# Transformer block: attention, window pooling, gated merge and convolutional feed-forward

A Trainium2 kernel in raw Bass, and a series of changes to it. Each change is traced through the code, then its result is given.

The kernel runs as phases (`PH_U` to `PH_DOWN`) of loop bodies, each with two or four groups that multiply 512 weight columns. The sync engine loads four weight tiles at a time into one of four `raw` slots; the scalar engine copies each two-tile chunk to `w_hi`, the vector engine subtracts to get `w_lo`, and the tensor engine multiplies, with `raw_full`, `hi_ready`, `half_used` and `chunk_used` ordering these steps over four chunk slots. Groups alternate between PSUM banks 0 to 3 and 4 to 7, and `halves` and `sums` add the two column halves and raise `sum_ready`. In `PH_GATE` the attention and pooling steps for one head are hooked between chunks and use the banks that the current group does not accumulate in. Every engine issues its stream in order, so each hook's place fixes what its engine has issued before it waits.

## The inputs

The reference program's inputs, by name, type and shape:

~~~text
x: float32 [1, 256, 2048]
c: float32 [1, 2048]
w_ada: float32 [1, 2048, 12288]
b_ada: float32 [1, 12288]
norm_mix_g: float32 [1, 2048]
w_in: float32 [1, 2048, 4096]
q_norm_g: float32 [1, 128]
k_norm_g: float32 [1, 128]
w_pool_grp: float32 [1, 4, 256, 256]
pool_scale: float32 [1, 1024]
w_attn_br: float32 [1, 1024, 2048]
w_pool_br: float32 [1, 1024, 2048]
w_gate: float32 [1, 2048, 4096]
b_gate: float32 [1, 4096]
w_o: float32 [1, 2048, 2048]
norm_ffn_g: float32 [1, 2048]
w_up: float32 [1, 2048, 11264]
conv_w: float32 [1, 3, 11264]
conv_b: float32 [1, 11264]
w_down: float32 [1, 5632, 2048]
~~~

## The kernel

This version passes the check below. Parts that the changes do not touch are left out, as marked.

~~~python
from contextlib import ExitStack
import concourse.bass as bass
import numpy as np
from concourse import mybir
F32 = mybir.dt.float32
F32R = mybir.dt.float32r
ALU = mybir.AluOpType
ACT = mybir.ActivationFunctionType
AX = mybir.AxisListType
P = 128
SEQ = 256
D = 2048
DT = D // P
HEADS = 8
HD = 128
POOL_WINDOWS = (2, 4, 8, 16)
PT = 1024 // P
FF = 5632
FT = FF // P
EPS = 1e-6
NEG = -1e30
SCALE = float(HD) ** -0.5
COLS = 512
GT = COLS // P
LOAD_T = 4
CHUNK_T = 2
RAW_SLOTS = 4
CHUNK_SLOTS = 4
PAD = max(POOL_WINDOWS)
QW = P + SEQ
FF2T = 2 * FT
PBLOCK_ROWS = [128, 58, FF2T, FF2T, FF2T, FF2T]
PBLOCK_COL = [sum(PBLOCK_ROWS[:n]) for n in range(7)]
PC_C, PC_GMIX, PC_BADA = 0, 16, 32
PC_GFFN, PC_PSCALE, PC_BGATE, PC_QG, PC_KG = 128, 144, 152, 184, 185
PC_CONV = PBLOCK_COL[2:6]
ADA_SH1, ADA_SC1, ADA_G1, ADA_SH2, ADA_SC2, ADA_G2 = 0, 4, 8, 12, 16, 20
class Phase:
    def __init__(self, before, bodies, loads, ada, lead=2, groups=2):
        self.loads, self.ada, self.lead, self.groups = loads, ada, lead, groups
        self.chunks = loads * LOAD_T // CHUNK_T
        self.body_loads = groups * loads + LOAD_T * ada
        self.body_chunks = groups * self.chunks
        self.load0 = before.load_end if before else 8 * 4
        self.chunk0 = before.chunk_end if before else 0
        self.group0 = before.group_end if before else 0
        self.ada0 = before.ada_end if before else 8
        self.load_end = self.load0 + bodies * self.body_loads
        self.chunk_end = self.chunk0 + bodies * self.body_chunks
        self.group_end = self.group0 + bodies * groups
        self.ada_end = self.ada0 + bodies * ada
    def group(self, it, g):
        return it * self.groups + (self.group0 + g)
    def chunk(self, it, g, c):
        return it * self.body_chunks + (self.chunk0 + g * self.chunks + c)
    def chunk_slot(self, g, c):
        return (g * self.chunks + c) % CHUNK_SLOTS
    def order(self, g):
        seq = [("main", m) for m in range(self.loads)]
        n = self.lead
        if self.ada == 1 and self.groups == 4:
            seq = seq[:2] + [("ada", g)] + seq[2:]
        elif self.ada == 1:
            seq = seq[:n] + [("ada", 2 * g)] + seq[n:n + 1] + [("ada", 2 * g + 1)] + seq[n + 1:]
        if self.ada == 2:
            seq = seq[:n] + [("ada", 0), ("ada", 1)] + seq[n:n + 1] + [("ada", 2), ("ada", 3)] + seq[n + 1:]
        return seq
    def pos(self, g, kind, n):
        return self.body_loads // self.groups * g + self.order(g).index((kind, n))
    def ada_before(self, it, g):
        return it * self.ada + (self.ada0 + (g if self.ada == 2 else 0))
    def reduces(self, g):
        return self.ada == 2 or (self.ada == 1 and g == self.groups - 1)
    def load(self, it, pos):
        return it * self.body_loads + (self.load0 + pos)
    def slot(self, it, pos):
        if isinstance(it, int):
            return self.load(it, pos) % RAW_SLOTS
        assert self.load0 % RAW_SLOTS == 0 and self.body_loads % RAW_SLOTS == 0
        return pos % RAW_SLOTS
    def landed(self, it, pos):
        if isinstance(it, int):
            return 16 * (self.load(it, pos) // RAW_SLOTS + 1)
        return it * (16 * self.body_loads // RAW_SLOTS) + 16 * ((self.load0 + pos) // RAW_SLOTS + 1)
    def used(self, it, pos, half):
        return it * (2 * self.body_loads) + (2 * (self.load0 + pos) + half)
PH_U = Phase(None, 1, 4, 1)
PH_QK = Phase(PH_U, 2, 4, 1)
PH_V = Phase(PH_QK, 1, 4, 1)
PH_GATE = Phase(PH_V, 4, 4, 1)
PH_BR = Phase(PH_GATE, 2, 2, 1, groups=4)
PH_WO = Phase(PH_BR, 2, 4, 1, lead=3)
PH_UP = Phase(PH_WO, 11, 4, 0)
PH_DOWN = Phase(PH_UP, 2, 11, 2, lead=3)
class Tally:
    def __init__(self, sem):
        self.sem, self.n, self.extra = sem, 0, None
    def inc(self, instruction):
        instruction.then_inc(self.sem, 1)
        self.n += 1
    def value(self):
        return self.n if self.extra is None else self.extra + self.n
    def enter(self, it, per, first=0):
        self.start, self.per = self.n, per
        self.extra = it * per + (-first * per)
    def leave(self, count):
        assert self.n - self.start == self.per, (self.n - self.start, self.per)
        self.n = self.start + count * self.per
        self.extra = None
def build_block(nc, x, c, w_ada, b_ada, norm_mix_g, w_in, q_norm_g, k_norm_g, w_pool_grp,
# ... lines 111 to 113 left out
    with ctx:
        cursor = [nc.sbuf_base + (-nc.sbuf_base) % 64]
        def at(name, shape, dt, offset):
            return nc.alloc_sbuf_tensor_at(name, shape, dt, offset=offset)
# ... lines 118 to 122 left out
        def sem(name):
            return ctx.enter_context(nc.semaphore(name))
# ... lines 125 to 143 left out
        def early(name, shape, offset, dt=F32):
            assert offset + int(np.prod(shape[1:])) * 4 <= FT * 2 * SEQ * 4
            return at(name, shape, dt, big + offset)
# ... lines 147 to 187 left out
        psum = ctx.enter_context(nc.psum_tensor("psum", [P, 8, 512], F32))
# ... lines 189 to 229 left out
        def tiles(w):
            return w.rearrange("(t p) n -> p t n", p=P)
        def rows(w, t0, col):
            return tiles(w)[:, t0:t0 + LOAD_T, bass.ds(col, COLS)]
        def flat(w):
            return w.rearrange("(t p) -> t p", p=P)
        block = ctx.enter_context(nc.Block())
        @block.sync
        def _(sp):
            def load(src, it, ph, pos):
                slot = ph.slot(it, pos)
                sp.wait_ge(half_used, ph.used(it, pos - RAW_SLOTS, 2))
                sp.dma_start(raw[:, slot, :, :], src).then_inc(raw_full[slot], 16)
# ... lines 243 to 264 left out
            with sp.Fori(0, 4) as it:
                body(PH_GATE, it, [(w_gate[0], it * COLS), (w_gate[0], it * COLS + D)], [it + ADA_SH2])
            with sp.Fori(0, 2) as it:
                body(PH_BR, it, [(w, it * (2 * COLS) + n * COLS) for n in range(2) for w in (w_attn_br[0], w_pool_br[0])],
                     [it + ADA_G1])
            with sp.Fori(0, 2) as it:
                body(PH_WO, it, [(w_o[0], it * (2 * COLS)), (w_o[0], it * (2 * COLS) + COLS)], [it + (ADA_G1 + 2)])
            with sp.Fori(0, 11) as it:
                body(PH_UP, it, [(w_up[0], it * COLS), (w_up[0], it * COLS + FF)], [0])
            for it in range(2):
                body(PH_DOWN, it, [(w_down[0], 2 * it * COLS), (w_down[0], (2 * it + 1) * COLS)],
# ... lines 276 to 279 left out
            def link(ins):
                step.inc(ins)
                pool.wait_ge(pool_step, step.value())
# ... lines 283 to 313 left out
            def stage(h, g):
                nc.gpsimd.tensor_copy(q_st[:, g:g + 1, :], qk[:, bass.ds(h, 1), 0, :])
                nc.gpsimd.tensor_copy(v_st[:, g, :, :], v_tok[:, :, bass.ds(h * HD, HD)]).then_inc(stage_ready, 1)
# ... lines 317 to 339 left out
        def _(act):
            def hi_chunk(ph, it, g, c):
                pos = ph.pos(g, "main", c * CHUNK_T // LOAD_T)
                if not (ph is PH_U and g == 0 and c < CHUNK_SLOTS):
                    act.wait_ge(chunk_used, ph.chunk(it, g, c - CHUNK_SLOTS + 1))
                if c % 2 == 0:
                    act.wait_ge(raw_full[ph.slot(it, pos)], ph.landed(it, pos))
                t0 = (c % 2) * CHUNK_T
                nc.scalar.activation(w_hi[:, ph.chunk_slot(g, c), :, :], raw[:, ph.slot(it, pos), t0:t0 + CHUNK_T, :],
                                     ACT.Copy).then_inc(hi_ready, 1)
            def head(ph, it, g, after=()):
                for c in range(4):
                    hi_chunk(ph, it, g, c)
                    if c in after:
                        after[c]()
            def rest(ph, it, g, after=(), c0=4):
                for c in range(c0, ph.loads * 2):
                    hi_chunk(ph, it, g, c)
                    if c in after:
                        after[c]()
            def halves(ph, it, g, half):
                act.wait_ge(chunk_used, ph.chunk(it, g, ph.chunks))
                if not (ph is PH_U and g == 0):
                    act.wait_ge(sum_ready, ph.group(it, g))
                nc.scalar.activation(half[:, :, :], psum[:, 4 * (g % 2):4 * (g % 2) + GT, SEQ:],
                                     ACT.Copy).then_inc(half_ready, 1)
# ... lines 366 to 397 left out
            with act.Fori(0, 3) as it:
                norm_hi(0, it * GT, GT, ADA_SH1 * GT, t_x)
            head(PH_U, 0, 0)
            norm_hi(0, 3 * GT, GT, ADA_SH1 * GT, t_x)
            scratch = x1_spill.rearrange("p (t n) -> p t n", n=SEQ)
            act.dma_start(scratch, xT[:, :, :]).then_inc(x_spilled, 16)
            rest(PH_U, 0, 0)
            head(PH_U, 0, 1)
            halves(PH_U, 0, 0, half_a)
            rest(PH_U, 0, 1)
            head(PH_QK, 0, 0)
            halves(PH_U, 0, 1, half_a)
            def rope_inputs(head0, which, gain):
# ... lines 411 to 414 left out
            def rope_rms(r, g):
                act.wait_ge(rope_mm, r + 1)
                nc.scalar.activation(root[:, :], bank[4 * (1 - g)][:, SEQ:SEQ + 2 * GT], ACT.Sqrt, bias=eps[:, 0:1],
                                     scale=1.0 / HD).then_inc(rope_root, 1)
            with act.Fori(0, 2) as it:
                rest(PH_QK, it, 0)
                head(PH_QK, it, 1)
                halves(PH_QK, it, 0, half_a)
                act.wait_ge(sum_ready, it * 2 + (PH_QK.group0 + 1))
                rope_inputs(it * GT, 0, PC_QG)
                rest(PH_QK, it, 1, after={5: lambda: rope_rms(it, 1)})
                head(PH_QK, it + 1, 0)
                halves(PH_QK, it, 1, half_a)
                act.wait_ge(rope_out, it + 1)
            def v_half(g):
                act.wait_ge(chunk_used, PH_V.chunk(0, g, PH_V.chunks))
                nc.scalar.activation(v_tok[:, 0, g * COLS:(g + 1) * COLS], bank[4 * g][:, :], ACT.Copy).then_inc(half_ready, 1)
            for g in range(2):
# ... lines 433 to 436 left out
                rope_inputs(g * GT, 1, PC_KG)
                rest(PH_V, 0, g, after={4: lambda: rope_rms(2 + g, g)})
                head(PH_V if g == 0 else PH_GATE, 0, 1 - g)
                v_half(g)
            def exponentials(it, g):
                act.wait_ge(max_ready, it * 2 + (g + 1))
                nc.scalar.activation(probs[:, g, 0:P], probs[:, g, 0:P], ACT.Exp, bias=stat[:, g, 2:3],
                                     scale=SCALE, accum_out=stat[:, g, 4:5])
                nc.scalar.activation(probs[:, g, P:QW], probs[:, g, P:QW], ACT.Exp, bias=stat[:, g, 3:4],
                                     scale=SCALE, accum_out=stat[:, g, 5:6]).then_inc(exp_ready, 1)
            def pool_hi(it, g):
                act.wait_ge(mix_mm, it * 2 + (g + 1))
                o = it * 2 + g
                nc.scalar.activation(poolT[:, bass.ds(o, 1), 0:SEQ], psum[:, 4 * (1 - g) + 3:4 * (1 - g) + 4, 0:SEQ],
                                     ACT.Copy, scale=par[:, bass.ds(o + PC_PSCALE, 1)]).then_inc(mix_hi, 1)
            def probs_turned(it, g):
                act.wait_ge(pt_mm, it * 2 + (g + 1))
                nc.scalar.activation(probsT[:, g, :], bank[4 * (1 - g) + 1][:, 0:QW], ACT.Copy).then_inc(pt_ready, 1)
            def attn_hi(it, g):
                act.wait_ge(o_mm, it * 2 + (g + 1))
                nc.scalar.activation(attnT[:, bass.ds(it * 2 + g, 1), 0:SEQ],
                                     psum[:, 4 * (1 - g) + 2:4 * (1 - g) + 3, 0:SEQ], ACT.Copy).then_inc(o_hi, 1)
            def sigmoids(it, g):
                act.wait_ge(sum_ready, it * 2 + (PH_GATE.group0 + g + 1))
                for ft in range(GT):
                    t = it * GT + (g * DT + ft)
                    nc.scalar.activation(gates[:, bass.ds(t, 1), :], gates[:, bass.ds(t, 1), :], ACT.Sigmoid,
                                         bias=par[:, bass.ds(t + PC_BGATE, 1)]).then_inc(gate_ready, 1)
            with act.Fori(0, 4) as it:
                for g in range(2):
                    wp = w_pool_grp[0].rearrange("g c n -> (g c) n").rearrange("(t p) n -> p t n", p=P)
                    act.dma_start(wp_st[:, g, :, :], wp[:, bass.ds(it * 2, 2), g * P:(g + 1) * P]).then_inc(wp_in[g], 16)
                    rest(PH_GATE, it, g, after={5: lambda: exponentials(it, g), 6: lambda: pool_hi(it, g)})
                    head(PH_GATE, it + g, 1 - g, after={0: lambda: probs_turned(it, g), 2: lambda: attn_hi(it, g)})
                    halves(PH_GATE, it, g, half_a)
                    sigmoids(it, g)
            act.wait_ge(attn_ready, HEADS)
            act.wait_ge(pool_ready, PT)
            act.dma_start(xT[:, :, :], scratch).then_inc(x_back, 16)
            def merged_hi(m):
                act.wait_ge(merge_sum, m + 1)
                nc.scalar.activation(hT[:, m * GT:(m + 1) * GT, 0:SEQ], y_sum[:, :, :], ACT.Copy).then_inc(merge_hi, 1)
            for n in range(8):
                it, g = n // 4, n % 4
                lag = {2: lambda: merged_hi(n // 2 - 1)} if n % 2 == 0 and n else ()
                head(PH_BR, it + (g == 3), (g + 1) % 4, after=lag)
                halves(PH_BR, it, g, half_a)
            merged_hi(3)
            with act.Fori(0, 2) as it:
                for g in range(2):
                    rest(PH_WO, it, g)
                    head(PH_WO, it + g, 1 - g)
                    halves(PH_WO, it, g, half_a)
                    act.wait_ge(x1_ready, it * 2 + (g + 1))
                    act.wait_ge(ss_ready, it * 2 + (g + 1))
                    nc.scalar.activation(sq_x1[:, :, :], xT[:, bass.ds(it * (2 * GT) + g * GT, GT), :],
                                         ACT.Square).then_inc(sq1_ready, 1)
            act.dma_start(scratch, xT[:, :, :]).then_inc(spilled, 16)
            nc.scalar.activation(root[:, 0:1], eps[:, 0:1], ACT.Sqrt)
            act.wait_ge(ss_mm, 1)
            nc.scalar.activation(rs_x[:, 0, :], bank[0][:, 0:SEQ], ACT.Sqrt, bias=eps[:, 0:1], scale=1.0 / D).then_inc(rt_ready, 1)
            norm_hi(DT, 0, DT, ADA_SH2 * GT, t_x1)
            act.wait_ge(spilled, 16)
            def tap2(it, g):
                act.wait_ge(sum_ready, it * 2 + (PH_UP.group0 + g + 1))
                for ft in range(GT):
                    t = it * GT + (g * FT + ft)
                    dst = conv_a if g == 0 else conv_b_
                    nc.scalar.activation(dst[:, ft:ft + 1, :], up_pad[:, ft:ft + 1, 2:], ACT.Identity,
                                         bias=par[:, bass.ds(t + PC_CONV[3], 1)],
                                         scale=par[:, bass.ds(t + PC_CONV[2], 1)]).then_inc(tap2_ready, 1)
            def silu(it):
                act.wait_ge(taps_ready, it * 2 + 1)
                nc.scalar.activation(conv_a[:, :, :], conv_a[:, :, :], ACT.Silu).then_inc(silu_a, 1)
            def glu_hi(it):
                act.wait_ge(glu_ready, it + 1)
                nc.scalar.activation(actT[:, bass.ds(it * GT, GT), 0:SEQ], conv_b_[:, :, :], ACT.Copy).then_inc(act_hi, 1)
            for c in (4, 5):
                hi_chunk(PH_UP, 0, 0, c)
            with act.Fori(0, 11) as it:
                rest(PH_UP, it, 0, c0=6)
                head(PH_UP, it, 1)
                halves(PH_UP, it, 0, half_b)
                tap2(it, 0)
                rest(PH_UP, it, 1, after={4: lambda: silu(it)})
                head(PH_UP, it + 1, 0)
                halves(PH_UP, it, 1, half_b)
                tap2(it, 1)
                for c in (4, 5):
                    hi_chunk(PH_UP, it + 1, 0, c)
                glu_hi(it)
            act.wait_ge(chunk_used, PH_UP.chunk_end)
            act.dma_start(x2T[:, :, :], scratch).then_inc(x1_back, 16)
            def copy_out(n, G, b):
                act.wait_ge(out_mm, n + 1)
                nc.scalar.activation(out_tok[:, G, 0, :], bank[b][:, :], ACT.Copy).then_inc(out_copied[0], 1)
            def store(n, G):
                for tok in range(2):
                    act.wait_ge(out_copied[tok], n + 1)
                    act.dma_start(out[0, tok * P:(tok + 1) * P, G * COLS:(G + 1) * COLS],
                                  out_tok[:, G, tok, :]).then_inc(stored, 16)
            for it in range(2):
                rest(PH_DOWN, it, 0, c0=4 if it else 6)
                head(PH_DOWN, it, 1)
                halves(PH_DOWN, it, 0, half_b)
                rest(PH_DOWN, it, 1, after={9: lambda: copy_out(it, 2 * it, 0), 12: lambda: store(it, 2 * it)})
                if it == 0:
                    head(PH_DOWN, 1, 0)
                halves(PH_DOWN, it, 1, half_b)
            for n, G, b in ((2, 1, 2), (3, 3, 0)):
# ... lines 547 to 550 left out
        def _(dve):
            step = Tally(dve_step)
            def link(ins):
                step.inc(ins)
                dve.wait_ge(dve_step, step.value())
            def lo_chunk(ph, it, g, c):
                pos = ph.pos(g, "main", c * CHUNK_T // LOAD_T)
                t0, sc = (c % 2) * CHUNK_T, ph.chunk_slot(g, c)
                dve.wait_ge(hi_ready, ph.chunk(it, g, c) + 1)
                nc.vector.tensor_tensor(w_lo[:, sc, :, :], raw[:, ph.slot(it, pos), t0:t0 + CHUNK_T, :],
                                        w_hi[:, sc, :, :].bitcast(F32), ALU.subtract).then_inc(half_used, 1)
            def ada_load(q, slot, landed, sums, used, pair=ada_acc):
                dve.wait_ge(raw_full[slot], landed)
                if q == 0:
                    if sums is not None:
                        dve.wait_ge(ada_sum, sums)
                else:
                    dve.wait_ge(half_used, used)
                for t in range(LOAD_T):
                    k = q * LOAD_T + t
                    w, s, acc = raw[:, slot, t, :], silu_c[:, k:k + 1], pair[:, k % 2, :]
                    if t >= 2:
                        dve.wait_ge(dve_step, step.value() - 1)
                    if k < 2:
                        ins = nc.vector.tensor_scalar(acc, w, s, None, ALU.mult)
                    else:
                        ins = nc.vector.scalar_tensor_tensor(out=acc, in0=w, scalar=s, in1=acc, op0=ALU.mult, op1=ALU.add)
                    if t < LOAD_T - 1:
                        step.inc(ins)
                    else:
                        ins.then_inc(half_used, 2)
            def mod_store(sums, w, b):
                dve.wait_ge(ada_sum, sums)
                nc.vector.tensor_tensor(mod[:, bass.ds(w * GT, GT)], bank[b][:, 0:GT],
                                        par[:, bass.ds(w * GT + PC_BADA, GT)], ALU.add).then_inc(mod_ready, 1)
            def head(ph, it, g, ada=None, after=()):
                for c in range(4):
                    lo_chunk(ph, it, g, c)
                    if c in after:
                        after[c]()
                    if c == 2 and ada:
                        mod_store(*ada)
            def rest(ph, it, g, after=(), c0=4):
                for kind, n in ph.order(g)[c0 // 2:]:
                    pos = ph.pos(g, kind, n)
                    if kind == "ada":
                        ada_load(n, ph.slot(it, pos), ph.landed(it, pos), ph.ada_before(it, g), ph.used(it, pos, 0))
                        continue
                    for c in (2 * n, 2 * n + 1):
                        lo_chunk(ph, it, g, c)
                        if c in after:
                            after[c]()
            def sums(ph, it, g, dst, half):
                dve.wait_ge(half_ready, ph.group(it, g) + 1)
                nc.vector.tensor_tensor(dst, psum[:, 4 * (g % 2):4 * (g % 2) + GT, 0:SEQ], half[:, :, :],
                                        ALU.add).then_inc(sum_ready, 1)
            def summed(ph, it, g):
                dve.wait_ge(sum_ready, ph.group(it, g) + 1)
            def gain_scale(gain, scale, t0, n):
                link(nc.vector.scalar_tensor_tensor(out=scale_a[:, bass.ds(t0, n)], in0=mod[:, bass.ds(t0 + scale, n)],
                                                    scalar=1.0, in1=par[:, bass.ds(t0 + gain, n)],
                                                    op0=ALU.add, op1=ALU.mult))
            def norm(first, t0, n, shift, buf):
                def lo(i):
                    dve.wait_ge(h_hi, t0 + (first + i + 1))
                    t = bass.ds(t0 + i, 1)
                    nc.vector.scalar_tensor_tensor(out=hT[:, t, SEQ:], in0=buf[:, i % 2:i % 2 + 1, :],
                                                   scalar=mod[:, bass.ds(t0 + (shift + i), 1)],
                                                   in1=hT[:, t, 0:SEQ].bitcast(F32), op0=ALU.add,
                                                   op1=ALU.subtract).then_inc(h_ready, 1)
                for i in range(n):
                    if i >= 2:
                        dve.wait_ge(h_ready, t0 + (first + i - 1))
                    t = bass.ds(t0 + i, 1)
                    nc.vector.scalar_tensor_tensor(out=buf[:, i % 2:i % 2 + 1, :], in0=xT[:, t, :], scalar=scale_a[:, t],
# ... lines 626 to 630 left out
            def accumulate(it, j):
                for q in range(LOAD_T):
                    ada_load(q, q, it * 32 + 16 * (j + 1), None, it * 16 + 2 * (4 * j + q), (ada_acc, acc_shift)[j])
            def mixer_store(it, j):
                mod_store(it * 2 + (j + 1), it + (ADA_SC1, ADA_SH1)[j], 4 + j)
            def mixer_norm(it, stored):
                dve.wait_ge(mod_ready, stored)
                gain_scale(PC_GMIX, ADA_SC1 * GT, it * GT, GT)
                norm(0, it * GT, GT, ADA_SH1 * GT, t_x)
# ... lines 640 to 653 left out
            for c in range(4):
                lo_chunk(PH_U, 0, 0, c)
            mixer_store(3, 1)
            mixer_norm(3, 8)
            dve.wait_ge(par_ready, 2)
            for g in range(2):
                rest(PH_U, 0, g)
                head(PH_U if g == 0 else PH_QK, 0, 1 - g, (PH_U.ada0 + 1, ADA_SC2, 0) if g else None)
                sums(PH_U, 0, g, u_pad[:, g * GT:(g + 1) * GT, PAD:], half_a)
            def broadcast(a, n):
                return a[:, None, :].to_broadcast([P, n, a.shape[1]])
            def turned(g):
                nc.vector.tensor_tensor(rb[:, :, :], psum[:, 4 * (1 - g):4 * (1 - g) + GT, 0:SEQ],
                                        broadcast(rope_c[:, SEQ:2 * SEQ], GT), ALU.mult).then_inc(rope_sin, 1)
# ... lines 668 to 672 left out
            with dve.Fori(0, 2) as it:
                step.enter(it, 12)
                for g in range(2):
                    rest(PH_QK, it, g, after={5: lambda: turned_q(it)} if g else ())
                    head(PH_QK, it + g, 1 - g, (it + PH_QK.ada0 + 1, it + (ADA_SC2 + 1), 0) if g else None)
                    sums(PH_QK, it, g, qk[:, bass.ds(it * GT, GT), g, :], half_a)
                dve.wait_ge(rope_out, it + 1)
# ... lines 680 to 693 left out
            for g in range(2):
                rest(PH_V, 0, g, after={4: lambda: turned_k(g)})
                head(PH_V if g == 0 else PH_GATE, 0, 1 - g, (PH_V.ada0 + 1, ADA_SC2 + 3, 2) if g else None,
                     after={1: lambda: keys(g)})
                dve.wait_ge(half_ready, PH_V.group(0, g) + 1)
                nc.vector.tensor_copy(v_tok[:, 1, g * COLS:(g + 1) * COLS], bank[4 * g + 1][:, :]).then_inc(sum_ready, 1)
            def maxima(it, g):
                dve.wait_ge(s_mm, it * 2 + (g + 1))
                b, pr, st = bank[4 * (1 - g)], probs[:, g, :], stat[:, g, :]
                for n, (lo, hi) in enumerate(((0, P), (P, QW))):
                    ins = nc.vector.scalar_tensor_tensor(out=pr[:, lo:hi], in0=b[:, lo:hi],
                                                         scalar=rsq[:, bass.ds(it * 4 + (2 * g + n), 1)],
                                                         in1=mask[:, lo:hi], op0=ALU.mult, op1=ALU.add)
                link(ins)
                nc.vector.reduce_max(st[:, 0:1], pr[:, 0:P], AX.X)
                link(nc.vector.reduce_max(st[:, 1:2], pr[:, P:QW], AX.X))
                nc.vector.tensor_scalar(st[:, 2:4], st[:, 0:2], -SCALE, None, ALU.mult).then_inc(max_ready, 1)
            def normalise(it, g):
                dve.wait_ge(exp_ready, it * 2 + (g + 1))
                pr, st = probs[:, g, :], stat[:, g, :]
                link(nc.vector.reciprocal(st[:, 6:8], st[:, 4:6]))
                nc.vector.tensor_scalar(pr[:, 0:P], pr[:, 0:P], st[:, 6:7], None, ALU.mult)
                nc.vector.tensor_scalar(pr[:, P:QW], pr[:, P:QW], st[:, 7:8], None, ALU.mult).then_inc(probs_ready, 1)
            def pool_lo(it, g):
                dve.wait_ge(mix_hi, it * 2 + (g + 1))
                o, b = it * 2 + g, 4 * (1 - g) + 3
                nc.vector.scalar_tensor_tensor(out=poolT[:, bass.ds(o, 1), SEQ:], in0=psum[:, b:b + 1, 0:SEQ],
                                               scalar=par[:, bass.ds(o + PC_PSCALE, 1)],
                                               in1=poolT[:, bass.ds(o, 1), 0:SEQ].bitcast(F32), op0=ALU.mult,
                                               op1=ALU.subtract).then_inc(pool_ready, 1)
            def attn_lo(it, g):
                dve.wait_ge(o_hi, it * 2 + (g + 1))
                h, b = it * 2 + g, 4 * (1 - g) + 2
                nc.vector.tensor_tensor(attnT[:, bass.ds(h, 1), SEQ:], psum[:, b:b + 1, 0:SEQ],
                                        attnT[:, bass.ds(h, 1), 0:SEQ].bitcast(F32), ALU.subtract).then_inc(attn_ready, 1)
            with dve.Fori(0, 4) as it:
                step.enter(it, 12 + 2 * 3)
                for g in range(2):
                    rest(PH_GATE, it, g, after={5: lambda: maxima(it, g), 6: lambda: normalise(it, g),
                                                7: lambda: pool_lo(it, g)})
                    head(PH_GATE, it + g, 1 - g, (it + (PH_GATE.ada0 + 1), it + ADA_SH2, 0) if g else None,
                         after={2: lambda: attn_lo(it, g)})
                    sums(PH_GATE, it, g, gates[:, bass.ds(it * GT + g * DT, GT), :], half_a)
                step.leave(4)
            def merged_lo(m):
                dve.wait_ge(merge_hi, m + 1)
                t = slice(m * GT, (m + 1) * GT)
                nc.vector.tensor_tensor(hT[:, t, SEQ:], y_sum[:, :, :], hT[:, t, 0:SEQ].bitcast(F32),
                                        ALU.subtract).then_inc(merged_ready, 1)
            dve.wait_ge(gate_ready, 2 * DT)
            for n in range(8):
                it, g = n // 4, n % 4
                rest(PH_BR, it, g)
                lag = {3: lambda: merged_lo(n // 2 - 1)} if n % 2 == 0 and n else ()
                store = (PH_BR.ada0 + it + 1, ADA_G1 + it, 0) if g == 3 else None
                head(PH_BR, it + (g == 3), (g + 1) % 4, store, after=lag)
                if n >= 3 and n % 2:
                    dve.wait_ge(merged_ready, n // 2)
                sums(PH_BR, it, g, (y_attn, y_sum)[g % 2][:, :, :], half_a)
            merged_lo(3)
            dve.wait_ge(merged_ready, 4)
            dve.wait_ge(x_back, 16)
            with dve.Fori(0, 2) as it:
                step.enter(it, 12)
                for g in range(2):
                    rest(PH_WO, it, g)
                    head(PH_WO, it + g, 1 - g, (it + (PH_WO.ada0 + 1), it + (ADA_G1 + 2), 0) if g else None)
                    sums(PH_WO, it, g, y_sum[:, :, :], half_a)
                    summed(PH_WO, it, g)
                    if g:
                        dve.wait_ge(mod_ready, it + (PH_WO.ada0 + 1))
                    for ft in range(GT):
                        t = it * (2 * GT) + (g * GT + ft)
                        ins = nc.vector.scalar_tensor_tensor(
                            out=xT[:, bass.ds(t, 1), :], in0=y_sum[:, ft:ft + 1, :], scalar=mod[:, bass.ds(t + ADA_G1 * GT, 1)],
                            in1=xT[:, bass.ds(t, 1), :], op0=ALU.mult, op1=ALU.add)
                    ins.then_inc(x1_ready, 1)
                step.leave(2)
            dve.wait_ge(mod_ready, ADA_G2)
            gain_scale(PC_GFFN, ADA_SC2 * GT, 0, DT)
            dve.wait_ge(rt_ready, 2)
            link(nc.vector.reciprocal(rs_x[:, 0, :], rs_x[:, 0, :]))
            norm(DT, 0, DT, ADA_SH2 * GT, t_x1)
            dve.wait_ge(spilled, 16)
            link(nc.vector.memset(up_pad[:, :, 0:2], 0.0))
            def taps(it, g):
                dst = conv_a if g == 0 else conv_b_
                def tap(ft, j):
                    w = par[:, bass.ds(it * GT + (PC_CONV[j] + g * FT + ft), 1)]
                    return nc.vector.scalar_tensor_tensor(out=dst[:, ft, :], in0=up_pad[:, ft, j:j + SEQ], scalar=w,
                                                          in1=dst[:, ft, :], op0=ALU.mult, op1=ALU.add)
                for ft in range(GT):
                    dve.wait_ge(tap2_ready, it * (2 * GT) + (g * GT + ft + 1))
                    step.inc(tap(ft, 1))
                for ft in range(GT):
                    dve.wait_ge(dve_step, step.value() - (GT - 1 - ft))
                    last = tap(ft, 0)
                last.then_inc(taps_ready, 1)
                dve.wait_ge(taps_ready, it * 2 + (g + 1))
            def glu(it):
                dve.wait_ge(silu_a, it + 1)
                nc.vector.tensor_tensor(conv_b_[:, :, :], conv_b_[:, :, :], conv_a[:, :, :], ALU.mult).then_inc(glu_ready, 1)
            def glu_lo(it):
                dve.wait_ge(act_hi, it + 1)
                t = bass.ds(it * GT, GT)
                nc.vector.tensor_tensor(actT[:, t, SEQ:], conv_b_[:, :, :], actT[:, t, 0:SEQ].bitcast(F32),
                                        ALU.subtract).then_inc(act_ready, 1)
                dve.wait_ge(act_ready, it + 1)
            for c in (4, 5):
                lo_chunk(PH_UP, 0, 0, c)
            with dve.Fori(0, 11) as it:
                step.enter(it, 2 * GT)
                for g in range(2):
                    rest(PH_UP, it, g, c0=4 if g else 6)
                    head(PH_UP, it + g, 1 - g)
                    sums(PH_UP, it, g, up_pad[:, :, 2:], half_b)
                    taps(it, g)
                for c in (4, 5):
                    lo_chunk(PH_UP, it + 1, 0, c)
                glu(it)
                glu_lo(it)
                step.leave(11)
            def copy_out(n, G, b):
                dve.wait_ge(out_mm, n + 1)
                nc.vector.tensor_copy(out_tok[:, G, 1, :], bank[b + 1][:, :]).then_inc(out_copied[1], 1)
            for it in range(2):
                for g in range(2):
                    G = 2 * it + g
                    rest(PH_DOWN, it, g, after={9: lambda: copy_out(it, 2 * it, 0)} if g else (), c0=4 if G else 6)
                    store = (PH_DOWN.ada0 + G + 1, ADA_G2 + G, 4 * (1 - g))
                    if G < 3:
                        head(PH_DOWN, it + g, 1 - g, store)
                    else:
                        mod_store(*store)
                    sums(PH_DOWN, it, g, conv_a[:, :, :], half_b)
# ... lines 829 to 841 left out
        def _(pe):
# ... lines 843 to 873 left out
            def group(ph, it, g, x, value=False, ready=None, between=(), ada_bank=0):
                if ph is not PH_U:
                    pe.wait_ge(sum_ready, ph.group(it, g - 1))
                if not (ph is PH_U and g == 0):
                    pe.wait_ge(mod_ready, ph.ada_before(it, g))
                n_chunks = ph.chunks
                for c in range(n_chunks):
                    if ready:
                        ready(c)
                    if c in between:
                        pe.wait_ge(sum_ready, ph.group(it, g))
                        between[c]()
                    if c == n_chunks - 1 and ph.reduces(g):
                        pe.wait_ge(half_used, ph.used(it, ph.pos(g, "ada", 3), 2))
                        pe.wait_ge(sum_ready, ph.group(it, g))
                        ada_reduce(4 * (1 - g % 2) + ada_bank)
                    main_chunk(ph, it, g, c, x, value)
# ... lines 891 to 934 left out
            def key_scale(r, g):
# ... lines 936 to 939 left out
                last.then_inc(k_mm, 1)
            group(PH_U, 0, 0, hT, ready=lambda c: pe.wait_ge(h_ready, (c + 1) * CHUNK_T))
            group(PH_U, 0, 1, hT)
            pe.wait_ge(const_in, 48)
            with pe.Fori(0, 2) as it:
                group(PH_QK, it, 0, hT)
                group(PH_QK, it, 1, hT, between={4: lambda: turn(it, 1)})
                pe.wait_ge(rope_sin, it + 1)
            for g in range(2):
                group(PH_V, 0, g, hT, value=True, ada_bank=2,
                      between={2: lambda: turn(2 + g, g), 5: lambda: key_scale(2 + g, g)})
                pe.wait_ge(k_ready, g + 1)
            def scores(it, g):
                pe.wait_ge(stage_ready, it * 2 + (g + 1))
                b = bank[4 * (1 - g)]
                k = qk[:, bass.ds(it * 2 + g, 1), 1, :].rearrange("p a n -> p (a n)")
                nc.tensor.matmul(b[:, 0:P], q_st[:, g, 0:P], k[:, 0:P], start=True, stop=True)
                nc.tensor.matmul(b[:, P:QW], q_st[:, g, P:SEQ], k, start=True, stop=True).then_inc(s_mm, 1)
            def turn_probs(it, g):
                pe.wait_ge(probs_ready, it * 2 + (g + 1))
                for n in range(3):
                    last = nc.tensor.transpose(bank[4 * (1 - g) + 1][:, n * P:(n + 1) * P],
                                               probs[:, g, n * P:(n + 1) * P], ident)
                last.then_inc(pt_mm, 1)
            def output(it, g):
                pe.wait_ge(pt_ready, it * 2 + (g + 1))
                b = bank[4 * (1 - g) + 2]
                nc.tensor.matmul(b[:, 0:SEQ], v_st[:, g, 0, :], probsT[:, g, 0:SEQ], start=True, stop=False)
                nc.tensor.matmul(b[:, P:SEQ], v_st[:, g, 1, :], probsT[:, g, SEQ:QW], start=False,
                                 stop=True).then_inc(o_mm, 1)
            def mix(it, g):
                pe.wait_ge(wp_in[g], it * 16 + 16)
                for t in range(2):
                    u = u_pad[:, bass.ds(it * 2 + t, 1), PAD:].rearrange("p a n -> p (a n)")
                    last = nc.tensor.matmul(bank[4 * (1 - g) + 3][:, 0:SEQ], wp_st[:, g, t, :], u,
                                            start=t == 0, stop=t == 1)
                last.then_inc(mix_mm, 1)
            pe.wait_ge(d_ready, 1)
            with pe.Fori(0, 4) as it:
                for g in range(2):
                    group(PH_GATE, it, g, hT, between={2: lambda: scores(it, g), 4: lambda: mix(it, g),
                                                      5: lambda: turn_probs(it, g), 7: lambda: output(it, g)})
                    pe.wait_ge(pool_ready, it * 2 + (g + 1))
                    pe.wait_ge(attn_ready, it * 2 + (g + 1))
            with pe.Fori(0, 2) as it:
                for g in range(4):
                    group(PH_BR, it, g, poolT if g % 2 else attnT)
            with pe.Fori(0, 2) as it:
                group(PH_WO, it, 0, hT,
                      ready=lambda c: pe.wait_ge(merged_ready, 3 if c < 6 else 4) if c in (0, 6) else None)
                group(PH_WO, it, 1, hT)
            pe.wait_ge(ss_ready, 4)
            pe.wait_ge(mod_ready, PH_WO.ada_end)
            for n, squares in enumerate((ss_x1, sq_x1)):
                if n:
                    pe.wait_ge(sq1_ready, 4)
                for ft in range(GT):
                    last = nc.tensor.matmul(bank[0][:, 0:SEQ], ones, squares[:, ft, :], start=n + ft == 0,
                                            stop=n + ft == GT)
            last.then_inc(ss_mm, 1)
            def result(tiles, b0):
                for tok in range(2):
                    for ft in range(GT):
                        last = nc.tensor.transpose(bank[b0 + tok][:, ft * P:(ft + 1) * P],
                                                   tiles[:, ft, tok * P:(tok + 1) * P], ident)
                last.then_inc(out_mm, 1)
            def even_result(it):
                pe.wait_ge(x2_ready, it * (2 * GT) + GT)
                result(x2_even, 0)
            with pe.Fori(0, 11) as it:
                group(PH_UP, it, 0, hT, ready=lambda c: pe.wait_ge(h_ready, DT + (c + 1) * CHUNK_T))
                group(PH_UP, it, 1, hT)
            with pe.Fori(0, 2) as it:
                group(PH_DOWN, it, 0, actT,
                      ready=lambda c: pe.wait_ge(act_ready, 10 if c < 20 else 11) if c in (0, 20) else None)
                group(PH_DOWN, it, 1, actT, between={8: lambda: even_result(it)})
                for n in range(2):
                    pe.wait_ge(out_copied[n], it + 1)
# ... lines 1018 to 1020 left out
_INS = ["x", "c", "w_ada", "b_ada", "norm_mix_g", "w_in", "q_norm_g", "k_norm_g", "w_pool_grp", "pool_scale",
        "w_attn_br", "w_pool_br", "w_gate", "b_gate", "w_o", "norm_ffn_g", "w_up", "conv_w", "conv_b", "w_down"]
def shape_constants():
# ... lines 1024 to 1030 left out
    rope = np.concatenate([np.tile(np.cos(ang), (2, 1)), np.tile(np.sin(ang), (2, 1)), turn], 1).astype(np.float32)
# ... lines 1032 to 1036 left out
def kernel(**inputs):
# ... lines 1038 to 1043 left out
    for name, a in given.items():
        arrays[f"in_{name}"] = a
        args.append(nc.dram_tensor(f"in_{name}", a.shape, mybir.dt.from_np(a.dtype), kind="ExternalInput").ap())
    args.append(nc.dram_tensor("out", (1, SEQ, D), F32, kind="ExternalOutput").ap())
    args.append(nc.dram_tensor("x1_spill", (P, DT * SEQ), F32, kind="Internal").ap())
# ... lines 1049 to 1052 left out
~~~

## The check

Each version is built for the chip and then run in the instruction-level simulator with its race detector on. The run must end, and the outputs must be finite and agree with the reference within bounds. A version can fail by a data race (a PSUM bank conflict among them), a semaphore race, a deadlock, NaN or inf, wrong values, a read of memory that it has not written, or a refusal by the build. The simulator fills memory that was never written with NaN and refuses most reads of bytes that still belong to an earlier tile.

## Change 1, to the kernel above

~~~diff
--- before.py
+++ after.py
@@ -590,13 +590,15 @@
                         after[c]()
                     if c == 2 and ada:
                         mod_store(*ada)
-            def rest(ph, it, g, after=(), c0=4):
+            def rest(ph, it, g, after=(), c0=4, before=()):
                 for kind, n in ph.order(g)[c0 // 2:]:
                     pos = ph.pos(g, kind, n)
                     if kind == "ada":
                         ada_load(n, ph.slot(it, pos), ph.landed(it, pos), ph.ada_before(it, g), ph.used(it, pos, 0))
                         continue
                     for c in (2 * n, 2 * n + 1):
+                        if c in before:
+                            before[c]()
                         lo_chunk(ph, it, g, c)
                         if c in after:
                             after[c]()
@@ -729,8 +731,8 @@
             with dve.Fori(0, 4) as it:
                 step.enter(it, 12 + 2 * 3)
                 for g in range(2):
-                    rest(PH_GATE, it, g, after={5: lambda: maxima(it, g), 6: lambda: normalise(it, g),
-                                                7: lambda: pool_lo(it, g)})
+                    rest(PH_GATE, it, g, after={5: lambda: maxima(it, g), 7: lambda: pool_lo(it, g)},
+                         before={6: lambda: normalise(it, g)})
                     head(PH_GATE, it + g, 1 - g, (it + (PH_GATE.ada0 + 1), it + ADA_SH2, 0) if g else None,
                          after={2: lambda: attn_lo(it, g)})
                     sums(PH_GATE, it, g, gates[:, bass.ds(it * GT + g * DT, GT), :], half_a)
@@ -978,7 +980,7 @@
             with pe.Fori(0, 4) as it:
                 for g in range(2):
                     group(PH_GATE, it, g, hT, between={2: lambda: scores(it, g), 4: lambda: mix(it, g),
-                                                      5: lambda: turn_probs(it, g), 7: lambda: output(it, g)})
+                                                      6: lambda: turn_probs(it, g), 7: lambda: output(it, g)})
                     pe.wait_ge(pool_ready, it * 2 + (g + 1))
                     pe.wait_ge(attn_ready, it * 2 + (g + 1))
             with pe.Fori(0, 2) as it:
~~~

The vector engine's `rest` gains a `before` hook, which runs `normalise` ahead of `lo_chunk` 6 instead of after it, and the tensor engine runs `turn_probs` before chunk 6 instead of chunk 5. Two things are to be checked: whether `exp_ready` can reach `normalise`'s count without `lo_chunk` 6 having run, and whether `pt_mm` reaches `probs_turned` in time for `output` to get `pt_ready`.

Body 0, group 0 of `PH_GATE` owns chunks 64 to 71. `exponentials` follows `hi_chunk` 5, which waits for `chunk_used` 66, and then waits for `max_ready` 1. `maxima` follows `lo_chunk` 5 and waits for `s_mm`, raised by `scores` before the third chunk is multiplied. Between `maxima` and `normalise` stands one `ada_load`, whose `half_used` wait counts only loads already worked off by the vector engine. `lo_chunk` 6 is no link in this chain, so `exp_ready` reaches 1 without it. The moved hook passes no `step.inc`, and a body still counts 12 + 6.

The tensor engine has multiplied 64 to 69 when it waits in `turn_probs`, so `chunk_used` is 70. Between `exponentials` and `probs_turned` the scalar engine needs 67, 68 and 69 for `hi_chunk` 6, 7 and the next 0, and `mix_mm`, raised before chunk 4. All are there. `normalise` raises `probs_ready`, `turn_probs` raises `pt_mm`, and `probs_turned` raises `pt_ready`. `lo_chunk` 6 follows `normalise` on `hi_ready` 71, so chunk 6 is supplied and `output`, before chunk 7, is released.

Verdict: it passes the check.

Result: the version passed the check.

## Change 2, to the kernel above

~~~diff
--- before.py
+++ after.py
@@ -467,7 +467,7 @@
                     wp = w_pool_grp[0].rearrange("g c n -> (g c) n").rearrange("(t p) n -> p t n", p=P)
                     act.dma_start(wp_st[:, g, :, :], wp[:, bass.ds(it * 2, 2), g * P:(g + 1) * P]).then_inc(wp_in[g], 16)
                     rest(PH_GATE, it, g, after={5: lambda: exponentials(it, g), 6: lambda: pool_hi(it, g)})
-                    head(PH_GATE, it + g, 1 - g, after={0: lambda: probs_turned(it, g), 2: lambda: attn_hi(it, g)})
+                    head(PH_GATE, it + g, 1 - g, after={1: lambda: probs_turned(it, g), 2: lambda: attn_hi(it, g)})
                     halves(PH_GATE, it, g, half_a)
                     sigmoids(it, g)
             act.wait_ge(attn_ready, HEADS)
~~~

In `PH_GATE` the scalar engine runs `probs_turned` after chunk 1 of the next group's `head` instead of after chunk 0. Two things are to be checked: whether `chunk_used` reaches the count that `hi_chunk` 1 awaits before the tensor engine stops in `output` on `pt_ready`, and whether the bank that `turn_probs` fills stays unwritten until `probs_turned` has copied it to `probsT`.

`hi_chunk` waits for `chunk_used` at `ph.chunk(it, g, c - CHUNK_SLOTS + 1)`. In body 0 group 0 owns chunks 64 to 71; chunk 1 of the next group is 73 and asks for 70, meaning chunks 0 to 5 of group 0. The tensor engine clears `turn_probs` with 69 counted, since `normalise` needs nothing from the scalar engine later than `hi_chunk` 6, at 67. It then multiplies chunks 5 and 6, so it stands in `output` with `chunk_used` 71. That covers 70, and an odd `c` has no `raw_full` wait, so `hi_chunk` 1 and then `probs_turned` run.

`turn_probs` writes `bank[4 * (1 - g) + 1]`: bank 5 for group 0, bank 1 for group 1. Chunks 5 and 6 accumulate in the other four banks, those that `sums` reads at `4 * (g % 2)`. `output` writes bank `4 * (1 - g) + 2` behind its `pt_ready` wait. For group 1 `ada_reduce` is given bank 0 and follows `output`, as does the next group. `pt_ready` is raised by the copying activation itself, so the bank is read before anything can rewrite it.

Verdict: it passes the check.

Result: the version passed the check.

## Change 3, on top of change 1

~~~diff
--- before.py
+++ after.py
@@ -467,7 +467,7 @@
                     wp = w_pool_grp[0].rearrange("g c n -> (g c) n").rearrange("(t p) n -> p t n", p=P)
                     act.dma_start(wp_st[:, g, :, :], wp[:, bass.ds(it * 2, 2), g * P:(g + 1) * P]).then_inc(wp_in[g], 16)
                     rest(PH_GATE, it, g, after={5: lambda: exponentials(it, g), 6: lambda: pool_hi(it, g)})
-                    head(PH_GATE, it + g, 1 - g, after={0: lambda: probs_turned(it, g), 2: lambda: attn_hi(it, g)})
+                    head(PH_GATE, it + g, 1 - g, after={1: lambda: probs_turned(it, g), 2: lambda: attn_hi(it, g)})
                     halves(PH_GATE, it, g, half_a)
                     sigmoids(it, g)
             act.wait_ge(attn_ready, HEADS)
@@ -731,8 +731,8 @@
             with dve.Fori(0, 4) as it:
                 step.enter(it, 12 + 2 * 3)
                 for g in range(2):
-                    rest(PH_GATE, it, g, after={5: lambda: maxima(it, g), 7: lambda: pool_lo(it, g)},
-                         before={6: lambda: normalise(it, g)})
+                    rest(PH_GATE, it, g, after={5: lambda: maxima(it, g), 6: lambda: normalise(it, g),
+                                                7: lambda: pool_lo(it, g)})
                     head(PH_GATE, it + g, 1 - g, (it + (PH_GATE.ada0 + 1), it + ADA_SH2, 0) if g else None,
                          after={2: lambda: attn_lo(it, g)})
                     sums(PH_GATE, it, g, gates[:, bass.ds(it * GT + g * DT, GT), :], half_a)
~~~

The scalar engine's `probs_turned` moves to after `head` chunk 1, and `normalise` returns to after `lo_chunk` 6, while `turn_probs` stays before the tensor engine's chunk 6. Two things are to be checked: whether `hi_chunk` 1 gets `chunk_used` from chunk 5 without needing `pt_ready`, and whether `probs_ready` can reach `turn_probs` with `lo_chunk` 6 ahead of `normalise` and chunk 6 not yet multiplied.

In body 0, group 0 (chunks 64 to 71) the next group's `hi_chunk` 1 asks for `chunk_used` 70, meaning chunks 64 to 69. In the version it starts from, the tensor engine has hooks before chunks 2, 4, 6 and 7. Chunk 5 therefore follows `mix` and chunk 4 directly, and only `output`, before chunk 7, waits for `pt_ready`. The count is 70 even while the tensor engine is still held in `turn_probs`, so `hi_chunk` 1 passes and `probs_turned` waits on `pt_mm` alone.

`lo_chunk` 6 waits for `hi_ready` 71. `hi_chunk` 6 follows `exponentials` and asks for `chunk_used` 67, with 70 counted; its load reuses the slot of main load 1, which `lo_chunk` 2 and 3 released. `exponentials` needs `max_ready`, raised after `lo_chunk` 5. So `lo_chunk` 6 runs, `normalise` finds `exp_ready` 1, and `probs_ready` rises with chunk 6 unmultiplied: its slot 2 was freed by chunk 2. `turn_probs` then raises `pt_mm`, `probs_turned` raises `pt_ready`, and `output` gets its count. The `before` hook has no caller left, and `step` still counts 18 per body.

Verdict: it passes the check.

Result: the version passed the check.

## Change 4, to the kernel above

~~~diff
--- before.py
+++ after.py
@@ -481,16 +481,20 @@
                 lag = {2: lambda: merged_hi(n // 2 - 1)} if n % 2 == 0 and n else ()
                 head(PH_BR, it + (g == 3), (g + 1) % 4, after=lag)
                 halves(PH_BR, it, g, half_a)
+            for c in (4, 5):
+                hi_chunk(PH_WO, 0, 0, c)
             merged_hi(3)
             with act.Fori(0, 2) as it:
                 for g in range(2):
-                    rest(PH_WO, it, g)
+                    rest(PH_WO, it, g, c0=4 if g else 6)
                     head(PH_WO, it + g, 1 - g)
                     halves(PH_WO, it, g, half_a)
                     act.wait_ge(x1_ready, it * 2 + (g + 1))
                     act.wait_ge(ss_ready, it * 2 + (g + 1))
                     nc.scalar.activation(sq_x1[:, :, :], xT[:, bass.ds(it * (2 * GT) + g * GT, GT), :],
                                          ACT.Square).then_inc(sq1_ready, 1)
+                for c in (4, 5):
+                    hi_chunk(PH_WO, it + 1, 0, c)
             act.dma_start(scratch, xT[:, :, :]).then_inc(spilled, 16)
             nc.scalar.activation(root[:, 0:1], eps[:, 0:1], ACT.Sqrt)
             act.wait_ge(ss_mm, 1)
@@ -511,8 +515,6 @@
             def glu_hi(it):
                 act.wait_ge(glu_ready, it + 1)
                 nc.scalar.activation(actT[:, bass.ds(it * GT, GT), 0:SEQ], conv_b_[:, :, :], ACT.Copy).then_inc(act_hi, 1)
-            for c in (4, 5):
-                hi_chunk(PH_UP, 0, 0, c)
             with act.Fori(0, 11) as it:
                 rest(PH_UP, it, 0, c0=6)
                 head(PH_UP, it, 1)
@@ -750,13 +752,15 @@
                 if n >= 3 and n % 2:
                     dve.wait_ge(merged_ready, n // 2)
                 sums(PH_BR, it, g, (y_attn, y_sum)[g % 2][:, :, :], half_a)
+            for c in (4, 5):
+                lo_chunk(PH_WO, 0, 0, c)
             merged_lo(3)
             dve.wait_ge(merged_ready, 4)
             dve.wait_ge(x_back, 16)
             with dve.Fori(0, 2) as it:
                 step.enter(it, 12)
                 for g in range(2):
-                    rest(PH_WO, it, g)
+                    rest(PH_WO, it, g, c0=4 if g else 6)
                     head(PH_WO, it + g, 1 - g, (it + (PH_WO.ada0 + 1), it + (ADA_G1 + 2), 0) if g else None)
                     sums(PH_WO, it, g, y_sum[:, :, :], half_a)
                     summed(PH_WO, it, g)
@@ -768,6 +772,8 @@
                             out=xT[:, bass.ds(t, 1), :], in0=y_sum[:, ft:ft + 1, :], scalar=mod[:, bass.ds(t + ADA_G1 * GT, 1)],
                             in1=xT[:, bass.ds(t, 1), :], op0=ALU.mult, op1=ALU.add)
                     ins.then_inc(x1_ready, 1)
+                for c in (4, 5):
+                    lo_chunk(PH_WO, it + 1, 0, c)
                 step.leave(2)
             dve.wait_ge(mod_ready, ADA_G2)
             gain_scale(PC_GFFN, ADA_SC2 * GT, 0, DT)
@@ -799,8 +805,6 @@
                 nc.vector.tensor_tensor(actT[:, t, SEQ:], conv_b_[:, :, :], actT[:, t, 0:SEQ].bitcast(F32),
                                         ALU.subtract).then_inc(act_ready, 1)
                 dve.wait_ge(act_ready, it + 1)
-            for c in (4, 5):
-                lo_chunk(PH_UP, 0, 0, c)
             with dve.Fori(0, 11) as it:
                 step.enter(it, 2 * GT)
                 for g in range(2):
~~~

Chunks 4 and 5 of each `PH_WO` group 0, and of the first `PH_UP` group, are converted one body earlier on both engines, replacing the `PH_UP` preamble. Two things are to be checked: whether the last body's `hi_chunk` calls get `chunk_used` without needing the later `norm_hi`, and whether `PH_WO` chunks 0 and 1 can be consumed before `merged_hi(3)` and `merged_lo(3)` run.

`PH_WO` has `chunk0` 160 and `chunk_end` 192. In the last body `hi_chunk(PH_WO, it + 1, 0, c)` names chunks 196 and 197, and the first waits for `chunk_used` 193. The phase's own chunks bring the count to 192; the next comes from chunk 0 of `PH_UP`. Before that chunk the tensor engine waits for `h_ready` at `DT + (c + 1) * CHUNK_T`, which is 18, and the mixer norm left it at 16.

The tiles above 16 come from `norm(DT, 0, DT, ADA_SH2 * GT, t_x1)`. The vector engine stands before it, at its new `lo_chunk` on `hi_ready` 197, while the scalar engine has raised 196. Each `lo` in `norm` also waits for `h_hi`, and `norm_hi(DT, 0, DT, ADA_SH2 * GT, t_x1)` comes after the scalar engine's stuck `hi_chunk`. Tensor waits for vector, vector for scalar, scalar for tensor.

The early pair before `merged_hi(3)` is sound. It asks for `chunk_used` 161 and 162, and chunks 0 to 5 of `PH_WO` need `merged_ready` at 3 and not at 4, a count which `merged_lo(2)` supplies at `n` = 6. The program stops at the end of the last body.

Verdict: it deadlocks.

Result: the version deadlocked.

~~~text
DeadlockException: Deadlock detected!
simulate(): machine quiescent with 6 timeline(s) still parked — deadlock:
  Core 0: PE waits for DVE, DVE waits for ACT, ACT waits for PE.
  The program has branches, so an instruction said to be still to come may never run.
  Core 0: PE is stuck at I-8286 (FusedRegOps, just before kernel.py:866): h_ready (Sem133) is 16 and must be >= 18. DVE I-3976 (TensorScalarPtr, kernel.py:619) would add 1, but comes 10 instructions after I-3960, where DVE is stuck; 15 more instructions would add to it.
  Core 0: DVE is stuck at I-3960 (TensorTensor, kernel.py:562): hi_ready (Sem110) is 196 and must be >= 197. ACT I-1826 (Activation, kernel.py:348) adds 1 on each pass of its loop, and ACT is stuck in that loop at I-1938; 113 more instructions would add to it.
[cut]
~~~

## Change 5, to the kernel above

~~~diff
--- before.py
+++ after.py
@@ -978,7 +978,7 @@
             with pe.Fori(0, 4) as it:
                 for g in range(2):
                     group(PH_GATE, it, g, hT, between={2: lambda: scores(it, g), 4: lambda: mix(it, g),
-                                                      5: lambda: turn_probs(it, g), 7: lambda: output(it, g)})
+                                                      6: lambda: turn_probs(it, g), 7: lambda: output(it, g)})
                     pe.wait_ge(pool_ready, it * 2 + (g + 1))
                     pe.wait_ge(attn_ready, it * 2 + (g + 1))
             with pe.Fori(0, 2) as it:
~~~

The tensor engine's `PH_GATE` group runs `turn_probs` before chunk 6 instead of before chunk 5, with the other engines' order unchanged. Two things are to be checked: whether `normalise`, placed after `lo_chunk` 6, can raise `probs_ready` while the tensor engine has consumed only chunks 0 to 5, and whether `probs_turned` can then raise `pt_ready` for `output` without needing chunk 6 consumed.

Body 0, group 0 of `PH_GATE` owns chunks 64 to 71. The vector engine's order is `lo_chunk` 5, `maxima`, one `ada_load`, `lo_chunk` 6, `normalise`. `lo_chunk` 6 waits for `hi_ready` 71, and `hi_chunk` 6 behind it waits for `chunk_used` 67, since its slot was last used by chunk 2. The tensor engine holds in `turn_probs` with 64 to 69 multiplied and the count at 70. `hi_chunk` 6 comes after `exponentials`, whose one wait is for `max_ready` 1, raised by `maxima` on the `s_mm` that `scores` gave before chunk 2. So `exp_ready` and `hi_ready` both arrive, and `normalise` raises `probs_ready` with chunk 6 still to come.

`turn_probs` then raises `pt_mm` 1. Ahead of `probs_turned` the scalar engine has `pool_hi`, `hi_chunk` 7 and the next group's `hi_chunk` 0. They need `mix_mm`, raised before chunk 4, and `chunk_used` 68 and 69, which chunks 67 and 68 supplied. `probs_turned` therefore copies bank 5 and raises `pt_ready` without chunk 6. The tensor engine multiplies chunk 6 in banks 0 to 3, and `output` finds its count before chunk 7.

Verdict: it passes the check.

Result: the version passed the check.
